# A change to a kernel

A Trainium2 kernel in Tile for eight cores. Each change is traced through the code before it is run; then its result is given, and at the end why.

## The inputs

From the reference program:

~~~python
D_MODEL = 2048
BATCH = 1
SEQ = 256
DEPTH = 1
CONV_WIDTH = D_MODEL // 2
DW_CONV_SIZE = 31
SG_WIDTH = D_MODEL // 2
SG_CHUNK = 128
SG_GROUPS = 8
SG_GROUP_DIM = SG_WIDTH // SG_GROUPS
N_HEADS = D_MODEL // 128
N_KV_GROUPS = 4
HEADS_PER_GROUP = N_HEADS // N_KV_GROUPS
HEAD_DIM = D_MODEL // 32
CMP_BLOCK = 32
CMP_STRIDE = 16
CMP_HIDDEN = 4 * HEAD_DIM
SLC_BLOCK = 64
SLC_TOP_N = 16
WINDOW = 512
NSA_Q_BLOCK = 64
D_FF = 5632
FFN_CONV_SIZE = 3
A_IN = 2 * CONV_WIDTH
B_IN = 2 * SG_WIDTH
Q_IN = N_HEADS * HEAD_DIM
KV_IN = 6 * N_KV_GROUPS * HEAD_DIM
NSA_GATE_IN = 3 * N_HEADS
MERGE_IN = 3 * D_MODEL
N_IN = A_IN + B_IN + Q_IN + KV_IN + NSA_GATE_IN + MERGE_IN
EPS = 1e-6
NEG = -1e30
FORCE = 1e4
kernel_name = "hybrid_conformer_gmlp_nsa_block"
~~~

The reference program's inputs, by name, type and shape, before any split over the cores:

~~~text
x: bfloat16 [1, 256, 2048]
norm_mix_pre: bfloat16 [1, 2048]
norm_mix_post: bfloat16 [1, 2048]
norm_ffn_pre: bfloat16 [1, 2048]
norm_ffn_post: bfloat16 [1, 2048]
w_in: bfloat16 [1, 2048, 12848]
conv_a_w: bfloat16 [1, 31, 1024]
conv_a_b: bfloat16 [1, 1024]
ln_a_g: bfloat16 [1, 1024]
ln_a_b: bfloat16 [1, 1024]
w_a_out: bfloat16 [1, 1024, 2048]
ln_b_g: bfloat16 [1, 1024]
ln_b_b: bfloat16 [1, 1024]
sg_w: bfloat16 [1, 8, 128, 128]
sg_b: bfloat16 [1, 8, 128]
w_b_out: bfloat16 [1, 1024, 2048]
cmp_pe_k: bfloat16 [1, 32, 64]
cmp_w1_k: bfloat16 [1, 32, 64, 256]
cmp_w2_k: bfloat16 [1, 256, 64]
cmp_pe_v: bfloat16 [1, 32, 64]
cmp_w1_v: bfloat16 [1, 32, 64, 256]
cmp_w2_v: bfloat16 [1, 256, 64]
w_c_out: bfloat16 [1, 1024, 2048]
w_o: bfloat16 [1, 2048, 2048]
w_up: bfloat16 [1, 2048, 11264]
ffn_conv_w: bfloat16 [1, 3, 11264]
ffn_conv_b: bfloat16 [1, 11264]
w_down: bfloat16 [1, 5632, 2048]
~~~

## The kernel

This version passes the check below.

~~~python
import concourse.bass as bass
import concourse.tile as tile
from concourse import mybir
BF = mybir.dt.bfloat16
F32 = mybir.dt.float32
I32 = mybir.dt.int32
ACTF = mybir.ActivationFunctionType
ALU = mybir.AluOpType
AX = mybir.AxisListType
ET = mybir.EngineType
GR = [list(range(8))]
C8 = ("core_a", "core_b", "hbm")
EPS = 1e-6
def input_shard_spec():
    return {
        "w_a_out": (None, None, C8),
        "w_b_out": (None, None, C8),
        "w_c_out": (None, None, C8),
        "w_o": (None, C8, None),
        "w_down": (None, None, C8),
        "sg_w": (None, C8, None, None),
        "sg_b": (None, C8, None),
        "conv_a_w": (None, None, C8),
        "conv_a_b": (None, C8),
        "ln_a_g": (None, C8),
        "ln_a_b": (None, C8),
        "ln_b_g": (None, C8),
        "ln_b_b": (None, C8),
        "norm_ffn_post": (None, C8),
        "cmp_w1_k": (None, C8, None, None),
        "cmp_w1_v": (None, C8, None, None),
        "cmp_pe_k": (None, C8, None),
        "cmp_pe_v": (None, C8, None),
    }
def kernel(tc, ins, outs):
    nc = tc.nc
    out = outs[0]
    V, S, G, T, SY = nc.vector, nc.scalar, nc.gpsimd, nc.tensor, nc.sync
    pid = SY.partition_id()
    pidv = V.partition_id()
    w_in = ins["w_in"][0]
    w_up = ins["w_up"][0]
    x = ins["x"][0]
    with tc.sbuf_pool(name="keep", bufs=1) as P, tc.psum_pool(name="ps", bufs=1) as PS:
        def kt(shape, dt, name):
            return P.tile(shape, dt, name=name)
        def b8(name):
            return P.tile([128, 4096], BF, name=name, tag="b8", bufs=5)
        def psA(shape, dt=F32):
            return PS.tile(shape, dt, name="psA", tag="psA", bufs=4)
        def psB(shape, dt=F32):
            return PS.tile(shape, dt, name="psB", tag="psB", bufs=2)
        def psC(shape, dt=F32):
            return PS.tile(shape, dt, name="psC", tag="psC", bufs=2)
        stg = kt([128, 8, 8], F32, "stg")
        KVg = kt([128, 8, 256], BF, "KVg")
        rcC = kt([64, 8, 60], BF, "rcC")
        rcH = kt([128, 8, 60], F32, "rcH")
        rcN = kt([128, 8, 12], F32, "rcN")
        Ag = kt([128, 8, 256], BF, "Ag")
        Bg = kt([128, 8, 256], BF, "Bg")
        Cg = kt([128, 8, 256], BF, "Cg")
        rcv = [kt([128, 8, 256], BF, f"rcv{h}") for h in range(2)]
        Hg = [kt([128, 8, 16, 16], BF, f"Hg{h}") for h in range(2)]
        X1g = [kt([128, 8, 2, 16], BF, f"X1g{h}") for h in range(2)]
        ac2 = [kt([128, 8, 128], BF, f"ac2{h}") for h in range(2)]
        acm = [kt([128, 4, 128], BF, f"acm{h}") for h in range(2)]
        act = [[rcv[0], KVg], [Ag, Bg]]
        stDg = [kt([128, 8, 1], F32, f"stDg{h}") for h in range(2)]
        Fg = [h[:].rearrange("p a b c -> p a (b c)") for h in Hg]
        shared = [stg, KVg, rcC, rcH, rcN, Ag, Bg, Cg, *rcv, *Hg, *X1g, *ac2, *acm, *stDg]
        xT = kt([128, 16, 256], BF, "xT")
        wxo = {n: kt([128, 8, 256], BF, f"w{n}o") for n in "bac"}
        wo = kt([128, 2, 2048], BF, "wo")
        ident = kt([128, 128], BF, "ident")
        identf = kt([128, 128], F32, "identf")
        ones = kt([128, 128], BF, "ones")
        mask01 = kt([128, 128], F32, "mask01")
        maskb = kt([128, 256], BF, "maskb")
        cmb = kt([128, 4, 15], F32, "cmb")
        cm01 = kt([128, 4, 15], F32, "cm01")
        prow0 = kt([47, 128], BF, "prow0")
        epsc = kt([128, 1], F32, "epsc")
        dum = kt([128, 1], F32, "dum")
        prow = kt([35, 128], BF, "prow")
        PW0 = kt([128, 16], F32, "PW0")
        PRM = kt([128, 35], F32, "PRM")
        fw = [kt([4, 704], BF, f"fw{h}") for h in range(2)]
        FPR = kt([128, 11, 4], F32, "FPR")
        xoT = kt([128, 16, 32], F32, "xoT")
        pbc = kt([128, 256], BF, "pbc")
        gt = kt([128, 3, 2, 256], BF, "gt")
        mg = [kt([128, 2, 128], BF, f"mg{i}") for i in range(2)]
        hist = kt([128, 11, 2], F32, "hist")
        corr = kt([128, 11, 2], F32, "corr")
        def rsqrt(pool, o, v, shape, name):
            b = pool.tile(shape, I32, name=f"{name}_b")
            t = pool.tile(shape, F32, name=f"{name}_t")
            V.tensor_scalar(b[:], v.bitcast(I32), -0.5, 1597463007.0, ALU.mult, ALU.add)
            y = b[:].bitcast(F32)
            for it in range(2):
                V.tensor_tensor(t[:], y, y, ALU.mult)
                V.scalar_tensor_tensor(t[:], t[:], -0.5, v, ALU.mult, ALU.mult)
                V.scalar_tensor_tensor(o, t[:], 1.5, y, ALU.add, ALU.mult)
                y = o
        def preload(f):
            S.activation(dum[:], epsc[:], f)
        def warm(n):
            p = psC([128, 128])
            for _ in range(n):
                T.matmul(p[:], ones[:], ones[:], start=True, stop=True)
        big = []
        DEPTH = 3
        def ld(o, i, throttle=True):
            d = SY.dma_start(out=o, in_=i)
            if throttle:
                if len(big) >= DEPTH:
                    tc.add_manual_dep(d.ins, big[-DEPTH].ins.name, mybir.DependencyInfo(mybir.DependencyClass.Sync, mybir.DependencyReason.DATA))
                big.append(d)
            return d
        def hold(load, after):
            tc.add_manual_dep(load.ins, after.ins.name, mybir.DependencyInfo(mybir.DependencyClass.Sync, mybir.DependencyReason.DATA))
        EA = tc.sbuf_pool(name="early", bufs=1)
        E = EA.__enter__()
        def et(shape, dt, name):
            return E.tile(shape, dt, name=name)
        MS = tc.manual_schedule()
        with MS, tc.collective(replica_groups=GR, shared_outs=[t[:] for t in shared], sems=28) as cc:
            sem_i = [0]
            def bcast(dst, src, pat, acquire, a2a=False, **kx):
                s = cc.sems[sem_i[0]]
                sem_i[0] += 1
                kw = dict(rearrange=pat) if a2a else dict(repeat=pat)
                inc = cc.remote_dma_broadcast_einops(dst, src, remote_sem=s, **kw, **kx)
                cc.wait_inc(s, inc, acquire=[acquire])
            AGP = "R p f -> S p R f"
            A2P = "R p S f -> S p R f"
            S.dma_start(out=prow0[0:16, :], in_=ins["norm_mix_pre"][0].rearrange("(a b) -> a b", b=128))
            S.dma_start(out=prow0[16:47, :], in_=ins["conv_a_w"][0])
            G.memset(identf[:], 1.0)
            G.affine_select(out=identf[:], in_=identf[:], pattern=[[-1, 128]], compare_op=ALU.is_equal, fill=0.0, base=0, channel_multiplier=1)
            V.memset(epsc[:], EPS)
            V.memset(ones[:], 1.0)
            preload(ACTF.Sqrt)
            V.tensor_copy(ident[:], identf[:])
            xtt = b8("xtt")
            xnn = b8("xnn")
            xt = [xtt[:, 2048 * i:2048 * i + 2048] for i in range(2)]
            for i in range(2):
                ld(xt[i], x[i * 128:(i + 1) * 128, :], False)
            def colload(t, t0, c0, n, parts=2):
                r = 16 // parts
                for h in range(parts):
                    ld(t[:, h * r:(h + 1) * r, t0:t0 + n], w_in[h * r * 128:(h + 1) * r * 128, bass.ds(c0, n)].rearrange("(k p) c -> p k c", p=128))
                    for _ in range(2 if h else 1):
                        if tiny:
                            ld(*tiny.pop(0), False)
            def w4(name):
                return et([128, 16, 128], BF, name)
            wKV, wQ, wV, wU, wG, wA = (w4(n) for n in ("wKV", "wQ", "wV", "wU", "wG", "wA"))
            wC = et([128, 16, 64], BF, "wC")
            wN = et([128, 2, 48], BF, "wN")
            w1t = et([64, 2, 4, 256], BF, "w1t")
            par = pid % 2
            grp = pid // 2
            kvc = grp * 64 + par * 512 + 5632
            perow = et([8, 64], BF, "perow")
            w2 = et([128, 2, 2, 64], BF, "w2")
            sgw = et([128, 128], BF, "sgw")
            brow = et([1, 384], BF, "brow")
            wM = [None] * 3
            wM_first = []
            def gload(j):
                t = b8(f"wM{j}")[:].rearrange("p (a b) -> p a b", b=256)
                for h in range(2):
                    d = ld(t[:, 8 * h:8 * h + 8], w_in[1024 * h:1024 * h + 1024, bass.ds(pid * 256 + 6704 + 2048 * j, 256)].rearrange("(k p) c -> p k c", p=128))
                    if j == 0 and h == 0:
                        wM_first.append(d)
                wM[j] = t
            tiny = [
                (prow[32:33, :], ins["conv_a_b"][:, :]),
                (prow[33:34, :], ins["ln_a_g"][:, :]),
                (prow[34:35, :], ins["ln_a_b"][:, :]),
                (prow[0:16, :], ins["norm_mix_post"][0].rearrange("(a b) -> a b", b=128)),
                (prow[16:32, :], ins["norm_ffn_pre"][0].rearrange("(a b) -> a b", b=128)),
                (brow[:, 0:128], ins["ln_b_g"][:, :]),
                (brow[:, 128:256], ins["ln_b_b"][:, :]),
                (brow[:, 256:384], ins["sg_b"][0]),
            ]
            for z, n in reversed(list(enumerate("kv"))):
                tiny.insert(5, (perow[4 * z:4 * z + 4, :], ins[f"cmp_pe_{n}"][0]))
            colload(wG, 0, pid * 128 + 1024, 128)
            colload(wA, 0, pid * 128, 128)
            colload(wC, 0, pid * 64 + 5120, 64, 1)
            ld(wN[:], w_in[bass.ds(pid * 256, 256), 6656:6704].rearrange("(j p) c -> p j c", p=128), False)
            colload(wKV, 0, kvc, 64, 1)
            colload(wKV, 64, kvc + 256, 64, 1)
            for z, n in enumerate("kv"):
                ld(w1t[:, z], ins[f"cmp_w1_{n}"][0].rearrange("l d h -> d l h"), False)
            for z, n in enumerate("kv"):
                tiny.append((w2[:, z], ins[f"cmp_w2_{n}"][0].rearrange("(t p) d -> p t d", p=128)))
            tiny.append((sgw[:], ins["sg_w"][0, 0]))
            colload(wV, 0, pid * 128 + 3072, 128)
            colload(wU, 0, pid * 128 + 2048, 128)
            colload(wQ, 0, pid * 128 + 4096, 128)
            ss = et([128, 4], F32, "ss")
            xn = [xnn[:, 2048 * i:2048 * i + 2048] for i in range(2)]
            rst = et([128, 2, 3], F32, "rst")
            hpr = et([128, 31], F32, "hpr")
            diag = et([128, 31, 128], BF, "diag")
            NP = 12
            DV = 14
            warm(40)
            S.activation(xn[0][:, 0:1024], xt[0][:, 0:1024], ACTF.Square, accum_out=ss[:, 0:1])
            V.scalar_tensor_tensor(xn[0][:, 1024:2048], xt[0][:, 1024:2048], 1.0, xt[0][:, 1024:2048], ALU.mult, ALU.mult, accum_out=ss[:, 1:2])
            V.tensor_tensor(rst[:, 0, 0:1], ss[:, 0:1], ss[:, 1:2], ALU.add)
            S.activation(rst[:, 0, 1:2], rst[:, 0, 0:1], ACTF.Sqrt, scale=1.0 / 2048, bias=epsc[:])
            pp0 = psC([128, 47], BF)
            T.transpose(pp0[:], prow0[:], ident[0:47, 0:47])
            V.reciprocal(rst[:, 0, 2:3], rst[:, 0, 1:2])
            S.activation(xn[1], xt[1], ACTF.Square, accum_out=ss[:, 2:3])
            S.activation(rst[:, 1, 1:2], ss[:, 2:3], ACTF.Sqrt, scale=1.0 / 2048, bias=epsc[:])
            wb = lambda a, n: PW0[:, a:a + n].unsqueeze(2).broadcast_to([128, n, 128])
            def xnorm(i, h):
                V.tensor_scalar(xn[i][:, 1024 * h:1024 * h + 1024], xt[i][:, 1024 * h:1024 * h + 1024], rst[:, i, 2:3], None, ALU.mult)
            def xtr(i, h):
                pts = []
                for u in range(2):
                    pt = psA([128, 4, 128], BF)
                    for k in range(4):
                        q = 8 * h + 4 * u + k
                        T.transpose(pt[:, k, :], xn[i][:, q * 128:(q + 1) * 128], ident[:])
                    pts.append(pt)
                return pts
            def xev(pt, i, q, eng):
                if eng == "v":
                    V.tensor_tensor(xT[:, q:q + 4, 128 * i:128 * i + 128], pt[:], wb(q, 4), ALU.mult)
                else:
                    for k in range(4):
                        S.activation(xT[:, q + k, 128 * i:128 * i + 128], pt[:, k, :], ACTF.Copy, scale=PW0[:, q + k:q + k + 1])
            xnorm(0, 0)
            V.tensor_copy(PW0[:], pp0[:, 0:16])
            xnorm(0, 1)
            V.tensor_scalar(hpr[:], pp0[:, 16:47], 0.5, None, ALU.mult)
            warm(10)
            a = xtr(0, 0)
            xev(a[0], 0, 0, "v")
            xev(a[1], 0, 4, "s")
            b = xtr(0, 1)
            V.reciprocal(rst[:, 1, 2:3], rst[:, 1, 1:2])
            xnorm(1, 0)
            xev(b[0], 0, 8, "v")
            xev(b[1], 0, 12, "s")
            xnorm(1, 1)
            warm(8)
            a = xtr(1, 0)
            xev(a[0], 1, 0, "v")
            xev(a[1], 1, 4, "s")
            b = xtr(1, 1)
            xev(b[0], 1, 8, "v")
            xev(b[1], 1, 12, "v")
            preload(ACTF.Gelu)
            xow = et([128, 2, 256], BF, "xow")
            V.tensor_copy(xow[:], xT[:, bass.ds(pidv * 2, 2), :])
            for k in range(NP):
                G.tensor_scalar(diag[:, 30 - k, :], ident[:], hpr[:, 30 - k:31 - k], None, ALU.mult)
            for k in range(DV, 31 - NP):
                V.tensor_scalar(diag[:, k, :], ident[:], hpr[:, k:k + 1], None, ALU.mult)
            G.memset(maskb[:], 0.0)
            G.affine_select(out=maskb[:, 128:256], in_=maskb[:, 128:256], pattern=[[-1, 128]], compare_op=ALU.is_ge, fill=-1e30, base=0, channel_multiplier=1)
            G.memset(mask01[:], 1.0)
            G.affine_select(out=mask01[:], in_=mask01[:], pattern=[[1, 128]], compare_op=ALU.is_ge, fill=0.0, base=0, channel_multiplier=-1)
            def mmT(ps, w, n=16):
                for k in range(n):
                    T.matmul(ps, w(k), xT[:, k, :], start=(k == 0), stop=(k == n - 1))
            def gate_mm(j, i, cs=(0, 1), pg=None, ks=(0, 16)):
                pg = pg or psA([128, 2, 128])
                for c in cs:
                    for k in range(*ks):
                        T.matmul(pg[:, c, :], wM[j][:, k, 128 * c:128 * c + 128], xT[:, k, 128 * i:128 * i + 128], start=(k == 0), stop=(k == 15))
                return j, i, cs, pg
            def gate_ev(j, i, cs, pg):
                c0, c1 = cs[0], cs[-1] + 1
                S.activation(gt[:, j, c0:c1, 128 * i:128 * i + 128], pg[:, c0:c1, :], ACTF.Tanh, scale=0.5)
            def gates(j, i, cs=(0, 1)):
                gate_ev(*gate_mm(j, i, cs))
            pa = [psA([128, 256]) for _ in range(2)]
            for i in range(2):
                for k in range(16):
                    T.matmul(pa[1][:, 128 * i:128 * i + 128], wG[:, k, :], xT[:, k, 128 * i:128 * i + 128], start=(k == 0), stop=(k == 15))
            tg = et([128, 256], F32, "tg")
            S.activation(tg[:], pa[1][:], ACTF.Tanh, scale=0.5)
            mmT(pa[0][:], lambda k: wA[:, k, :])
            hA = et([128, 286], BF, "hA")
            V.memset(hA[:, 0:30], 0.0)
            V.scalar_tensor_tensor(hA[:, 30:286], tg[:], 1.0, pa[0][:], ALU.add, ALU.mult)
            cacc = [et([128, 256], F32, f"cacc{q}") for q in range(2)]
            def vtaps(a, b):
                for k in range(a, b):
                    c = cacc[k % 2]
                    if k < 2:
                        V.tensor_scalar(c[:], hA[:, k:k + 256], hpr[:, k:k + 1], None, ALU.mult)
                    else:
                        V.scalar_tensor_tensor(c[:], hA[:, k:k + 256], hpr[:, k:k + 1], c[:], ALU.mult, ALU.add)
            vtaps(0, 5)
            pc = psA([64, 256])
            mmT(pc[:], lambda k: wC[:, k, :])
            sC = et([64, 8, 4, 15], BF, "sC")
            cv = pc[0:64, :].rearrange("p (n q l) -> p q l n", q=4, l=4)
            V.tensor_copy(sC[:, 0:4], cv[:, :, :, 0:15])
            S.copy(sC[:, 4:8], cv[:, :, :, 1:16])
            bcast(rcC[:], sC[:].rearrange("p s l n -> p s (l n)"), A2P, rcC[:], a2a=True)
            for i in range(2):
                for t, fill in ((cmb, -1e30), (cm01, 0.0)):
                    if i == 0:
                        G.memset(t[:], 0.0 if fill else 1.0)
                    G.affine_select(out=t[:, 2 * i:2 * i + 2, :], in_=t[:, 2 * i:2 * i + 2, :], pattern=[[0, 2], [-16, 15]], compare_op=ALU.is_ge, fill=fill, base=128 * i - 31, channel_multiplier=1)
            pp = psC([128, 35], BF)
            T.transpose(pp[:], prow[:], ident[0:35, 0:35])
            V.tensor_copy(PRM[:], pp[:])
            pw = lambda a, n=1: PRM[:, a:a + n]
            hgb = et([128, 2], F32, "hgb")
            V.tensor_scalar(hgb[:], pw(33, 2), 0.5, None, ALU.mult)
            vtaps(5, 9)
            pkv = psA([128, 256])
            mmT(pkv[:], lambda k: wKV[:, k, :])
            kvs = et([128, 256], BF, "kvs")
            S.copy(kvs[:], pkv[:])
            bcast(KVg[:], kvs[:], AGP, KVg[:])
            ppe = psC([64, 8], BF)
            T.transpose(ppe[:], perow[:], ident[0:8, 0:8])
            peT = et([64, 8], BF, "peT")
            V.tensor_copy(peT[:], ppe[:])
            png = psC([128, 2, 48])
            for i in range(2):
                for j in range(2):
                    T.matmul(png[:, i, :], xow[:, j, 128 * i:128 * i + 128], wN[:, j, :], start=(j == 0), stop=(j == 1))
            sN = et([128, 8, 2, 6], F32, "sN")
            V.tensor_copy(sN[:], png[:].rearrange("p i (s c) -> p s i c", s=8))
            bcast(rcN[:], sN[:].rearrange("p s i c -> p s (i c)"), A2P, rcN[:], a2a=True)
            vtaps(9, DV)
            V.scalar_tensor_tensor(cacc[0][:], cacc[0][:], pw(32), cacc[1][:], ALU.add, ALU.add)
            prw = psC([128, 384])
            T.matmul(prw[:], ones[0:1, :], brow[:], start=True, stop=True)
            brep = et([128, 384], BF, "brep")
            S.copy(brep[:], prw[:])
            gbc, bbc, sgb = (brep[:, 128 * q:128 * q + 128] for q in range(3))
            py = psA([128, 256])
            for k in range(DV, 31):
                T.matmul(py[:], diag[:, k, :], hA[:, k:k + 256], start=(k == DV), stop=(k == 30))
            yy = et([128, 2, 256], BF, "yy")
            V.tensor_tensor(yy[:, 0, :], py[:], cacc[0][:], ALU.add)
            V.tensor_tensor(yy[:, 1, :], yy[:, 0, :], yy[:, 0, :], ALU.mult)
            kk = et([128, 256], BF, "kk")
            vT = et([128, 256], BF, "vT")
            g2 = (pidv // 2) * 2
            for b in range(2):
                V.tensor_copy(kk[64 * b:64 * b + 64, :], KVg[0:64, bass.ds(g2 + b, 1), :].rearrange("p o t -> p (o t)"))
            for b in range(2):
                V.tensor_copy(vT[64 * b:64 * b + 64, :], KVg[64:128, bass.ds(g2 + b, 1), :].rearrange("p o t -> p (o t)"))
            pv = psA([128, 2, 128])
            gv = et([128, 2, 128], F32, "gv")
            stS = et([128, 2, 2, 2], F32, "stS")
            junk = et([128, 2, 128], F32, "junk")
            for i in range(2):
                for k in range(16):
                    T.matmul(pv[:, i, :], xT[:, k, 128 * i:128 * i + 128], wV[:, k, :], start=(k == 0), stop=(k == 15))
            for i in range(2):
                S.activation(gv[:, i, :], pv[:, i, :], ACTF.Gelu, accum_out=stS[:, 0, 1, i:i + 1])
            for i in range(2):
                V.scalar_tensor_tensor(junk[:, i, :], gv[:, i, :], 1.0, gv[:, i, :], ALU.mult, ALU.mult, accum_out=stS[:, 1, 1, i:i + 1])
            pm = psC([128, 2, 2])
            for s in range(2):
                for i in range(2):
                    T.matmul(pm[:, s, i:i + 1], yy[:, s, 128 * i:128 * i + 128], ones[:, 0:1], start=True, stop=True)
            V.tensor_copy(stS[:, :, 0, :], pm[:])
            bcast(stg[:], stS[:].rearrange("p s b i -> p (s b i)"), AGP, stg[:])
            ngt = et([128, 2, 6], F32, "ngt")
            V.tensor_reduce(ngt[:].rearrange("p i c -> p (i c)"), rcN[:].rearrange("p r f -> p f r"), AX.X, ALU.add)
            ph = psB([128, 4, 61])
            rc = rcC[:].rearrange("p (z g) (l n) -> p z g l n", z=2, l=4)
            for z in range(2):
                for t in range(2):
                    for l in range(4):
                        w = w1t[:, z, l, 128 * t:128 * t + 128]
                        T.matmul(ph[:, 2 * z + t, 0:60], w, rc[:, z, :, l, :], start=(l == 0), stop=(l == 3))
                    for l in range(4):
                        w = w1t[:, z, l, 128 * t:128 * t + 128]
                        T.matmul(ph[:, 2 * z + t, 60:61], w, peT[:, 4 * z + l:4 * z + l + 1], start=(l == 0), stop=(l == 3))
            hb = et([128, 4], F32, "hb")
            V.tensor_copy(hb[:], ph[:, :, 60])
            sH = et([128, 4, 2, 4, 15], F32, "sH")
            for a in range(4):
                e = V.tensor_scalar(sH[:, :, :, a, :], ph[:, a, 0:60].rearrange("p (g n) -> p g n", g=4).unsqueeze(2).broadcast_to([128, 4, 2, 15]), hb[:, a:a + 1], None, ALU.add)
                if a == 0:
                    sh0 = e
            bcast(rcH[:], sH[:].rearrange("p g d a n -> p (g d) (a n)"), A2P, rcH[:], a2a=True)
            gload(0)
            gload(1)
            gload(2)
            hold(wM_first[0], sh0)
            for n in "bac":
                ld(wxo[n][:], ins[f"w_{n}_out"][0].rearrange("(k p) c -> p k c", p=128))
            for k in range(2):
                wo_ld = ld(wo[:, k], ins["w_o"][0, 128 * k:128 * k + 128, :])
            pu = psA([128, 256])
            mmT(pu[:], lambda k: wU[:, k, :])
            gu = et([128, 256], F32, "gu")
            S.activation(gu[:], pu[:], ACTF.Gelu)
            preload(ACTF.Exp)
            R = et([128, 2, 2, 2], F32, "R")
            V.tensor_reduce(R[:].rearrange("p s b i -> p (s b i)"), stg[:].rearrange("p r f -> p f r"), AX.X, ALU.add)
            V.tensor_scalar(R[:], R[:], 1.0 / 1024, None, ALU.mult)
            vA = et([128, 2, 2], F32, "vA")
            V.scalar_tensor_tensor(vA[:], R[:, 0], -1.0, R[:, 0], ALU.mult, ALU.mult)
            V.scalar_tensor_tensor(vA[:], vA[:], EPS, R[:, 1], ALU.add, ALU.add)
            rm = et([128, 2, 2, 2], F32, "rm")
            rsqrt(E, rm[:, 0], vA[:], [128, 2, 2], "rA")
            V.scalar_tensor_tensor(rm[:, 1], R[:, 0], -1.0, rm[:, 0], ALU.mult, ALU.mult)
            S.activation(ngt[:], ngt[:], ACTF.Tanh, scale=0.5)
            V.tensor_scalar(ngt[:], ngt[:], 1.0, 0.5, ALU.add, ALU.mult)
            qs = et([128, 256], BF, "qs")
            qx = et([128, 256], BF, "qx")
            pq = psA([128, 256])
            mmT(pq[:], lambda k: wQ[:, k, :])
            S.mul(qs[:], pq[:], 0.125)
            for h in range(2):
                S.copy(qx[64 * h:64 * h + 64, :], qs[64 - 64 * h:128 - 64 * h, :])
            qd = lambda h, b: (qs if h == b else qx)[64 * b:64 * b + 64, :]
            rs = et([128, 2, 4], F32, "rs")
            nm = et([128, 2, 4], F32, "nm")
            cf = et([128, 2, 4], F32, "cf")
            pr = [et([128, 4, 128 * (i + 1)], BF, f"pr{i}") for i in range(2)]
            pT = [et([128, 4, i + 1, 128], BF, f"pT{i}") for i in range(2)]
            def scores(i, b):
                n = 128 * (i + 1)
                sc = psB([128, 2, n])
                T.matmul(sc[:], ident[:], maskb[:, 256 - n:256].unsqueeze(1).broadcast_to([128, 2, n]), start=True, stop=False)
                for h in range(2):
                    T.matmul(sc[:, h, :], qd(h, b)[:, 128 * i:128 * i + 128], kk[64 * b:64 * b + 64, 0:n], start=False, stop=(h == 1))
                V.tensor_reduce(nm[:, i, 2 * b:2 * b + 2], sc[:], AX.X, ALU.max, negate=True)
                for h in range(2):
                    u = 2 * b + h
                    S.activation(pr[i][:, u, :], sc[:, h, :], ACTF.Exp, bias=nm[:, i, u:u + 1], accum_out=rs[:, i, u:u + 1])
            def pscale(i):
                V.reciprocal(cf[:, i, :], rs[:, i, :])
                yield
                V.tensor_tensor(cf[:, i, :].rearrange("p (b h) -> p b h", b=2), cf[:, i, :].rearrange("p (b h) -> p b h", b=2), ngt[:, i, :].rearrange("p (h g) -> p g h", h=2)[:, 1:3, :], ALU.mult)
                yield
                for u in range(4):
                    V.tensor_scalar(pr[i][:, u, :], pr[i][:, u, :], cf[:, i, u:u + 1], None, ALU.mult)
                    yield
            def ptrans(i):
                ptp = psC([128, 4, i + 1, 128], BF)
                for u in range(4):
                    for z in range(i + 1):
                        T.transpose(ptp[:, u, z, :], pr[i][:, u, 128 * z:128 * z + 128], ident[:])
                (V.tensor_copy if i == 0 else S.copy)(pT[i][:], ptp[:])
            ptw = psC([128, 128], BF)
            T.transpose(ptw[:], sgw[:], ident[:])
            pvt = psC([128, 2, 128], BF)
            for z in range(2):
                T.transpose(pvt[:, z, :], vT[:, 128 * z:128 * z + 128], ident[:])
            pb = psA([128, 2, 2, 128])
            for s in range(2):
                for i in range(2):
                    T.matmul(pb[:, s, i, :], rm[:, s, 0, i:i + 1].broadcast_to([128, 128]), identf[:], start=True, stop=True)
            vh = et([128, 2, 128], F32, "vh")
            vb = et([128, 2, 128], BF, "vb")
            for i in range(2):
                G.tensor_scalar(vh[:, i, :], gv[:, i, :], rm[:, 0, 1, i:i + 1], rm[:, 1, 1, i:i + 1], ALU.mult, ALU.add)
            G.tensor_tensor(vh[:], vh[:], gbc.unsqueeze(1).broadcast_to([128, 2, 128]), ALU.mult)
            G.tensor_tensor(vb[:], vh[:], bbc.unsqueeze(1).broadcast_to([128, 2, 128]), ALU.add)
            hz = et([128, 4, 15], F32, "hz")
            V.tensor_reduce(hz[:].rearrange("p a n -> p (a n)"), rcH[:].rearrange("p r f -> p f r"), AX.X, ALU.add)
            th = et([128, 4, 15], F32, "th")
            S.activation(th[:], hz[:], ACTF.Tanh, scale=0.5)
            sgT = et([128, 128], BF, "sgT")
            V.tensor_tensor(sgT[:], ptw[:], mask01[:], ALU.mult)
            vt = et([128, 2, 128], BF, "vt")
            V.tensor_copy(vt[:], pvt[:])
            yc = et([128, 256], F32, "yc")
            V.tensor_tensor(yc[:], yy[:, 0, :], pb[:, 0].rearrange("p a b -> p (a b)"), ALU.mult)
            V.tensor_scalar(th[:], th[:], 1.0, 0.5, ALU.add, ALU.mult)
            V.tensor_tensor(yc[:], yc[:], pb[:, 1].rearrange("p a b -> p (a b)"), ALU.add)
            hs = et([128, 4, 15], F32, "hs")
            V.tensor_tensor(hs[:], th[:], hz[:], ALU.mult)
            tA = et([128, 256], F32, "tA")
            S.activation(tA[:], yc[:], ACTF.Tanh, scale=hgb[:, 0:1], bias=hgb[:, 1:2])
            ya = et([128, 256], F32, "ya")
            G.tensor_scalar(ya[:], yc[:], hgb[:, 0:1], hgb[:, 1:2], ALU.mult, ALU.add)
            scores(0, 0)
            hh = et([128, 4, 15], BF, "hh")
            V.tensor_copy(hh[:], hs[:])
            hl = et([128, 2, 15], BF, "hl")
            V.tensor_tensor(hl[:], hs[:, 0:2], hh[:, 0:2], ALU.subtract)
            scores(0, 1)
            g00 = gate_mm(0, 0, (0,))
            pkc = psC([64, 15])
            for t in range(2):
                for z, h_ in enumerate((hh, hl)):
                    T.matmul(pkc[:], w2[:, 0, t, :], h_[:, t, :], start=(t == 0 and z == 0), stop=(t == 1 and z == 1))
            pvc = psC([15, 64])
            for t in range(2):
                T.matmul(pvc[:], hh[:, 2 + t, :], w2[:, 1, t, :], start=(t == 0), stop=(t == 1))
            kcs = et([64, 1], F32, "kcs")
            V.tensor_reduce(kcs[:], pkc[:], AX.X, ALU.add)
            V.tensor_scalar(kcs[:], kcs[:], 1.0 / 15, None, ALU.mult)
            kc = et([64, 15], BF, "kc")
            V.tensor_scalar(kc[:], pkc[:], kcs[:], None, ALU.subtract)
            vc = et([15, 64], BF, "vc")
            S.copy(vc[:], pvc[:])
            gate_mm(0, 0, (1,), g00[3])
            aact = et([128, 256], BF, "aact")
            V.scalar_tensor_tensor(aact[:], tA[:], 1.0, ya[:], ALU.add, ALU.mult)
            bcast(Ag[:], aact[:], AGP, Ag[:])
            scc = psC([128, 2, 2, 15])
            for i in range(2):
                for h in range(2):
                    T.matmul(scc[:, i, h, :], qd(h, 0)[:, 128 * i:128 * i + 128], kc[:], start=True, stop=True)
            gate_ev(0, 0, (0, 1), g00[3])
            s1 = et([128, 4, 15], F32, "s1")
            m1 = et([128, 4], F32, "m1")
            e1 = et([128, 4, 15], F32, "e1")
            pcm = et([128, 4, 15], BF, "pcm")
            p0, p1 = pscale(0), pscale(1)
            nxt = lambda p: next(p, None)
            nxt(p0)
            V.tensor_tensor(s1[:], scc[:].rearrange("p i h n -> p (i h) n"), cmb[:], ALU.add)
            nxt(p0)
            V.tensor_reduce(m1[:], s1[:], AX.X, ALU.max)
            nxt(p0)
            V.tensor_tensor(s1[:], s1[:], m1[:].unsqueeze(2).broadcast_to([128, 4, 15]), ALU.subtract)
            S.activation(e1[:], s1[:], ACTF.Exp)
            for _ in range(4):
                nxt(p0)
            scores(1, 0)
            V.tensor_tensor(e1[:], e1[:], cm01[:], ALU.mult)
            V.tensor_reduce(m1[:], e1[:], AX.X, ALU.add)
            scores(1, 1)
            V.tensor_scalar(m1[:], m1[:], 1e-30, None, ALU.max)
            pf = psA([128, 2, 128])
            for i in range(2):
                T.matmul(pf[:, i, :], vb[:, i, :], sgT[:], start=True, stop=True)
            fs = et([128, 2, 128], F32, "fs")
            bact = et([128, 256], BF, "bact")
            gates(1, 0, (0,))
            V.reciprocal(m1[:], m1[:])
            V.tensor_tensor(fs[:], pf[:], sgb.unsqueeze(1).broadcast_to([128, 2, 128]), ALU.add)
            V.tensor_tensor(m1[:].rearrange("p (i h) -> p i h", i=2), m1[:].rearrange("p (i h) -> p i h", i=2), ngt[:].rearrange("p i (h g) -> p i g h", h=2)[:, :, 0, :], ALU.mult)
            V.tensor_tensor(bact[:], fs[:].rearrange("p a b -> p (a b)"), gu[:], ALU.mult)
            bcast(Bg[:], bact[:], AGP, Bg[:])
            V.tensor_tensor(pcm[:], e1[:], m1[:].unsqueeze(2).broadcast_to([128, 4, 15]), ALU.mult)
            ptrans(0)
            for _ in range(7):
                nxt(p1)
            gates(1, 0, (1,))
            ptc = psC([15, 4, 128], BF)
            for u in range(4):
                T.transpose(ptc[:, u, :], pcm[:, u, :], ident[:])
            pTc = et([15, 4, 128], BF, "pTc")
            V.tensor_copy(pTc[:], ptc[:])
            gates(2, 0, (0,))
            ptrans(1)
            gates(2, 0, (1,))
            gates(0, 1, (0,))
            po = psA([128, 256])
            for i in range(2):
                for h in range(2):
                    o = po[64 * h:64 * h + 64, 128 * i:128 * i + 128]
                    for b in range(2):
                        for z in range(i + 1):
                            T.matmul(o, vt[:, z, 64 * b:64 * b + 64], pT[i][:, 2 * b + h, z, :], start=(b == 0 and z == 0), stop=False)
                    T.matmul(o, vc[:], pTc[:, 2 * i + h, :], start=False, stop=True)
            oT = et([128, 256], BF, "oT")
            o_done = S.copy(oT[:], po[:])
            hold(wo_ld, o_done)
            bcast(Cg[:], oT[:], AGP, Cg[:])
            EA.__exit__(None, None, None)
            LA = tc.sbuf_pool(name="late", bufs=1, reuse_waits="tile")
            L = LA.__enter__()
            def lt(shape, dt, name, **k):
                return L.tile(shape, dt, name=name, **k)
            small = []
            xob = b8("xo")
            xo = xob[0:32, 0:2048]
            for i in range(2):
                small.append((xo[16 * i:16 * i + 16, :], x[bass.ds(pid * 16 + 128 * i, 16), :]))
            for h in range(2):
                small.append((fw[h][0:3, :], ins["ffn_conv_w"][0, :, bass.ds(pid * 704 + 5632 * h, 704)]))
                small.append((fw[h][3:4, :], ins["ffn_conv_b"][:, bass.ds(pid * 704 + 5632 * h, 704)]))
            small.append((pbc[:], ins["norm_ffn_post"][0].partition_broadcast(128)))
            wu = lt([128, 16, 1408], BF, "wu")
            wul = {}
            for tag, c0, o0, n, parts in (("ga", 0, 0, 448, 4), ("va", 5632, 768, 384, 4), ("gb", 448, 448, 256, 2), ("vb", 5632 + 384, 1152, 256, 2), ("vm", 5632 + 640, 704, 64, 1)):
                r = 16 // parts
                for q in range(parts):
                    wul[tag, q] = ld(wu[:, r * q:r * q + r, o0:o0 + n], w_up[128 * r * q:128 * r * (q + 1), bass.ds(pid * 704 + c0, n)].rearrange("(k p) c -> p k c", p=128))
                    if (tag, q) == ("ga", 3):
                        for _ in range(6):
                            ld(*small.pop(0), False)
                    elif tag == "va" and small:
                        ld(*small.pop(0), False)
            hold(wul["ga", 0], o_done)
            GI = {"a": 0, "b": 1, "c": 2}
            G_ = {"a": Ag, "b": Bg, "c": Cg}
            def branch_mm(i, n):
                p = psA([128, 2, 128])
                for c in range(2):
                    for k in range(8):
                        T.matmul(p[:, c, :], wxo[n][:, k, 128 * c:128 * c + 128], G_[n][:, k, 128 * i:128 * i + 128], start=(k == 0), stop=(k == 7))
                return p
            def branch_ev(i, n, p):
                m = lt([128, 2, 128], F32, f"m{n}", tag=f"m{n}", bufs=2)
                V.scalar_tensor_tensor(m[:], gt[:, GI[n], :, 128 * i:128 * i + 128], 1.0, p[:], ALU.add, ALU.mult)
                return m
            def branch_out(i, n):
                return branch_ev(i, n, branch_mm(i, n))
            sndb = b8("snd")
            snd = [sndb[:, 2048 * i:2048 * i + 2048].rearrange("p (s j t) -> p s j t", s=8, t=16) for i in range(2)]
            def wo_mm(i, jq):
                    p = psA([128, 4, 128])
                    for jj in range(4):
                        j = 4 * jq + jj
                        for k in range(2):
                            T.matmul(p[:, jj, :], wo[:, k, 128 * j:128 * j + 128], mg[i][:, k, :], start=(k == 0), stop=(k == 1))
                    return p
            def wo_ev(i, jq, p):
                dst = snd[i][:, :, 4 * jq:4 * jq + 4, :].rearrange("p s j t -> p j s t")
                src = p[:].rearrange("p j (s t) -> p j s t", s=8)
                if jq % 2 == 0:
                    return S.mul(dst, src, 0.5)
                else:
                    return V.tensor_scalar(dst, src, 0.5, None, ALU.mult)
            def wo_send(i):
                bcast(rcv[i][:], snd[i].rearrange("p s j t -> p s (j t)"), A2P, rcv[i][:], a2a=True)
            bc16 = lambda a: a.unsqueeze(2).broadcast_to([128, 16, 16])
            bcj = lambda a: a.unsqueeze(1).broadcast_to([128, 16, 16])
            st = [dict() for _ in range(2)]
            def sum_mm(i):
                st[i]["mx"] = mx = psB([128, 16, 16])
                for r in range(8):
                    T.matmul(mx[:].rearrange("p a b -> p (a b)"), ident[:], rcv[i][:, r, :], start=(r == 0), stop=(r == 7))
            def sum_ev(i):
                d = st[i]
                d["sq"] = sq = lt([128, 16, 16], BF, f"sq{i}")
                S.activation(sq[:], d["mx"][:], ACTF.Square)
                d["xw"] = xw = lt([128, 16, 16], F32, f"xw{i}")
                V.tensor_tensor(xw[:], d["mx"][:], bc16(pw(0, 16)), ALU.mult)
            def norm_sum(i):
                sum_mm(i)
                sum_ev(i)
            def stat_mm(i, n):
                p = psC([128, 16])
                for j in range(16):
                    T.matmul(p[:], ones[:], st[i][n][:, j, :], start=(j == 0), stop=(j == 15))
                st[i]["p" + n] = p
            def rstd(i, n, name):
                r = lt([128, 16], F32, name)
                q = lt([128, 16], F32, name + "q")
                S.activation(r[:], st[i]["p" + n][:], ACTF.Sqrt, scale=1.0 / 2048, bias=epsc[:])
                V.reciprocal(q[:], r[:])
                return q
            def norm_post(i):
                d = st[i]
                r1 = rstd(i, "sq", f"r1{i}")
                d["x1"] = x1 = lt([128, 16, 16], F32, f"x1{i}")
                V.tensor_tensor(x1[:], d["xw"][:], bcj(r1[:]), ALU.mult)
                V.tensor_tensor(x1[:], x1[:], xoT[:, :, 16 * i:16 * i + 16], ALU.add)
                d["sq2"] = sq2 = lt([128, 16, 16], BF, f"sq2{i}")
                S.activation(sq2[:], x1[:], ACTF.Square)
                d["hw"] = hw = lt([128, 16, 16], F32, f"hw{i}")
                (V if i == 0 else G).tensor_tensor(hw[:], x1[:], bc16(pw(16, 16)), ALU.mult)
            def norm_pre(i):
                d = st[i]
                r2 = rstd(i, "sq2", f"r2{i}")
                h2 = lt([128, 16, 16], BF, f"h2{i}")
                e = V.tensor_tensor(h2[:], d["hw"][:], bcj(r2[:]), ALU.mult)
                if i == 0:
                    hold(wul["gb", 1], e)
                bcast(Hg[i][:].rearrange("p r j t -> p r (j t)"), h2[:].rearrange("p j t -> p (j t)"), AGP, Hg[i][:])
            def send_x1(i):
                d = st[i]
                x1b = lt([128, 8, 32], BF, f"x1b{i}")
                S.copy(x1b[:], d["x1"][:].rearrange("p (s j) t -> p s (j t)", s=8))
                bcast(X1g[i][:].rearrange("p r j t -> p r (j t)"), x1b[:], A2P, X1g[i][:], a2a=True)
            m = {}
            def half_ba(i):
                m[i] = branch_out(i, "a")
                b = branch_out(i, "b")
                V.tensor_tensor(m[i][:], m[i][:], b[:], ALU.add)
            def half_c(i):
                c = branch_out(i, "c")
                V.tensor_tensor(mg[i][:], c[:], m[i][:], ALU.add)
            half_ba(0)
            gates(0, 1, (1,))
            half_c(0)
            gates(1, 1, (0,))
            for jq in range(4):
                e = wo_ev(0, jq, wo_mm(0, jq))
            hold(wul["va", 0], e)
            wo_send(0)
            gates(1, 1, (1,))
            gates(2, 1)
            preload(ACTF.Sqrt)
            norm_sum(0)
            pxo = psC([128, 16, 32], BF)
            for k in range(16):
                T.transpose(pxo[:, k, :], xo[:, 128 * k:128 * k + 128], ident[0:32, 0:32])
            V.tensor_copy(xoT[:], pxo[:])
            pfw = psA([128, 11, 4], BF)
            for h in range(2):
                for j in range(5):
                    T.transpose(pfw[:, 5 * h + j, :], fw[h][:, 128 * j:128 * j + 128], ident[0:4, 0:4])
                T.transpose(pfw[64 * h:64 * h + 64, 10, :], fw[h][:, 640:704], ident[0:4, 0:4])
            stat_mm(0, "sq")
            a1 = branch_mm(1, "a")
            norm_post(0)
            b1 = branch_mm(1, "b")
            stat_mm(0, "sq2")
            c1 = branch_mm(1, "c")
            m[1] = branch_ev(1, "a", a1)
            b = branch_ev(1, "b", b1)
            V.tensor_tensor(m[1][:], m[1][:], b[:], ALU.add)
            norm_pre(0)
            c = branch_ev(1, "c", c1)
            V.tensor_tensor(mg[1][:], c[:], m[1][:], ALU.add)
            V.tensor_copy(FPR[:, 0:5], pfw[:, 0:5])
            V.tensor_copy(FPR[0:64, 10:11], pfw[0:64, 10:11])
            V.tensor_scalar(FPR[:, 5:10], pfw[:, 5:10], 0.5, None, ALU.mult)
            V.tensor_scalar(FPR[64:128, 10:11], pfw[64:128, 10:11], 0.5, None, ALU.mult)
            for jq in range(4):
                e = wo_ev(1, jq, wo_mm(1, jq))
            hold(wul["vb", 1], e)
            wo_send(1)
            send_x1(0)
            wd = [b8(f"wd{q}")[:].rearrange("p (r j c) -> p r j c", r=8, c=256) for q in range(2)]
            wde = b8("wde")
            wd2 = wde[:, 0:2048].rearrange("p (r c) -> p r c", c=256)
            wdm = wde[:, 2048:3072].rearrange("p (q c) -> p q c", c=256)
            wdn = ins["w_down"][0]
            for q in range(2):
                for r in range(8):
                    ld(wd[q][:, r], wdn[704 * r + 256 * q:704 * r + 256 * q + 256, :].rearrange("(j p) c -> p j c", p=128), r % 4 == 0)
            wv = wdn.rearrange("(r q) c -> q r c", q=704)
            ld(wd2, wv[512:640])
            for r in range(8):
                ld(wdm[16 * r:16 * r + 16], wdn[704 * r + 640:704 * r + 704, :].rearrange("(q p) c -> p q c", p=16), False)
            fsl = lambda h, j, a: FPR[:, 5 * h + j, a:a + 1]
            def up_mm(i, j, gap=None):
                p = [psA([128, 128]) for _ in range(2)]
                for h in range(2):
                    if h and gap:
                        gap()
                    for k in range(16):
                        w = wu[:, k, 768 * h + 128 * j:768 * h + 128 * j + 128]
                        T.matmul(p[h][:], w, Hg[i][:, :, k, :], start=(k == 0), stop=(k == 15))
                return p
            def mix_mm(i):
                p = psA([128, 128])
                for k in range(16):
                    T.matmul(p[:], wu[:, k, 640:768], Hg[i][:, :, k, :], start=(k == 0), stop=(k == 15))
                return p
            side = [iter(())]
            def tick():
                next(side[0], None)
            def tap0(y, p, f, hd):
                S.activation(y, p, ACTF.Identity, bias=f(3), scale=f(2))
                if hd is not None:
                    S.copy(hd, p[:, 126:128])
            def tap12(y, p, f, c):
                V.scalar_tensor_tensor(y[:, 1:128], p[:, 0:127], f(1), y[:, 1:128], ALU.mult, ALU.add)
                tick()
                V.scalar_tensor_tensor(y[:, 2:128], p[:, 0:126], f(0), y[:, 2:128], ALU.mult, ALU.add)
                tick()
                if c is not None:
                    G.tensor_tensor(y[:, 0:2], y[:, 0:2], c, ALU.add)
            def up_conv(i, j, p, mid=None):
                y = [lt([128, 128], F32, f"y{h}", tag=f"y{h}", bufs=5) for h in range(2)]
                for h in range(2):
                    tap0(y[h][:], p[h][:], lambda a: fsl(h, j, a), hist[:, 5 * h + j, :] if i == 0 else None)
                for h in range(2):
                    tap12(y[h][:], p[h][:], lambda a: fsl(h, j, a), corr[:, 5 * h + j, :] if i == 1 else None)
                    if h == 0 and mid:
                        mid()
                return y, lt([128, 128], F32, "t", tag="t", bufs=5)
            def up_act(y, t, o):
                S.activation(t[:], y[0][:], ACTF.Tanh, scale=0.5)
                V.scalar_tensor_tensor(t[:], t[:], 1.0, y[0][:], ALU.add, ALU.mult)
                tick()
                V.tensor_tensor(o, t[:], y[1][:], ALU.mult)
                tick()
            def mix_conv(i, p):
                y = lt([128, 128], F32, "ym", tag="ym", bufs=2)
                f = lambda a: FPR[:, 10, a:a + 1]
                tap0(y[:], p[:], f, hist[:, 10, :] if i == 0 else None)
                tap12(y[:], p[:], f, corr[:, 10, :] if i == 1 else None)
                t = lt([128, 2, 128], F32, "tm", tag="tm", bufs=2)
                return y, t
            def mix_act(i, y, t):
                S.activation(t[64:128, 0, :], y[0:64, :], ACTF.Tanh, scale=0.5)
                S.copy(t[64:128, 1, :], y[0:64, :])
                V.scalar_tensor_tensor(t[64:128, 0, :], t[64:128, 0, :], 1.0, t[64:128, 1, :], ALU.add, ALU.mult)
                tick()
                am = lt([128, 128], BF, "am", tag="am", bufs=2)
                V.tensor_tensor(am[64:128, :], t[64:128, 0, :], y[64:128, :], ALU.mult)
                bcast(acm[i][:], am[64:128, :], "R (q p) f -> S (R p) q f", acm[i][:], sizes={"p": 16})
            ats = {}
            def finish(i, j, y, t):
                if j == "m":
                    mix_act(i, y, t)
                    return
                if j == 4:
                    at = lt([128, 128], BF, "at4", tag="at4", bufs=2)
                    up_act(y, t, at[:])
                    bcast(ac2[i][:], at[:], AGP, ac2[i][:])
                    return
                if j % 2 == 0:
                    ats[i, j // 2] = lt([128, 2, 128], BF, "at", tag="at", bufs=3)
                at = ats[i, j // 2]
                up_act(y, t, at[:, j % 2, :])
                if j % 2 == 1:
                    bcast(act[i][j // 2][:], at[:].rearrange("p j t -> p (j t)"), AGP, act[i][j // 2][:])
            x1t = []
            x1ps = [lt([128, 2, 8, 16], BF, f"x1p{i}") for i in range(2)]
            def x1_tokens(i):
                x1p = x1ps[i]
                px = psC([128, 256], BF)
                for j in range(2):
                    T.transpose(px[:, 128 * j:128 * j + 128], x1p[:, j].rearrange("p r t -> p (r t)"), ident[:])
                t = lt([128, 256], F32, f"x1t{i}")
                S.copy(t[:], px[:])
                x1t.append(t)
            order = [0, 1, 2, 3, "m", 4]
            pend = []
            def up_tile(i, j, mid=None, flush=1, gap=None, half=None):
                p = mix_mm(i) if j == "m" else up_mm(i, j, gap)
                if mid:
                    mid()
                y, t = mix_conv(i, p) if j == "m" else up_conv(i, j, p, half)
                while len(pend) >= flush:
                    finish(*pend.pop(0))
                pend.append((i, j, y, t))
            def second_norm():
                norm_pre(1)
                send_x1(1)
            up_tile(0, 0, None, 9)
            up_tile(0, 1, lambda: stat_mm(1, "sq"), 9, lambda: norm_sum(1), lambda: norm_post(1))
            up_tile(0, 2, lambda: stat_mm(1, "sq2"), 1, None, second_norm)
            up_tile(0, 3)
            for j in ("m", 4):
                up_tile(0, j)
            finish(*pend.pop())
            f0, f1 = FPR[:, :, 0], FPR[:, :, 1]
            ctmp = lt([128, 11], F32, "ctmp")
            V.tensor_tensor(corr[:, :, 1], f0, hist[:, :, 1], ALU.mult)
            V.tensor_tensor(ctmp[:], f1, hist[:, :, 1], ALU.mult)
            V.tensor_tensor(corr[:, :, 0], f0, hist[:, :, 0], ALU.mult)
            V.tensor_tensor(corr[:, :, 0], corr[:, :, 0], ctmp[:], ALU.add)
            for i in range(2):
                G.tensor_copy(x1ps[i][:], X1g[i][:].rearrange("p r j t -> p j r t"))
            def down(i):
                p = psB([128, 256])
                first = [True]
                def mm(l, r, last=False):
                    T.matmul(p[:], l, r, start=first[0], stop=last)
                    first[0] = False
                for q in range(2):
                    a = act[i][q][:].rearrange("p r (j t) -> p r j t", j=2)
                    for r in range(8):
                        for j in range(2):
                            mm(a[:, r, j, :], wd[q][:, r, j, :])
                for q in range(4):
                    mm(acm[i][:, q, :], wdm[:, q, :])
                for r in range(8):
                    mm(ac2[i][:, r, :], wd2[:, r, :], r == 7)
                stD = lt([128, 1], F32, f"stD{i}")
                jk = lt([128, 256], F32, f"jk{i}")
                S.activation(jk[:], p[:], ACTF.Square, accum_out=stD[:])
                bcast(stDg[i][:], stD[:], AGP, stDg[i][:])
                z = lt([128, 256], F32, f"z{i}")
                V.tensor_tensor(z[:], p[:], pbc[:], ALU.mult)
                return z
            def down_rstd():
                b = lt([128, 1], I32, "rDb")
                q = lt([128, 4], F32, "rDq")
                v, t = q[:, 0:1], q[:, 1:2]
                V.tensor_reduce(v, stDg[0][:].rearrange("p r s -> p s r"), AX.X, ALU.add)
                yield
                V.tensor_scalar(v, v, 1.0 / 2048, EPS, ALU.mult, ALU.add)
                yield
                V.tensor_scalar(b[:], v.bitcast(I32), -0.5, 1597463007.0, ALU.mult, ALU.add)
                yield
                y = b[:].bitcast(F32)
                for it in range(2):
                    V.tensor_tensor(t, y, y, ALU.mult)
                    yield
                    V.scalar_tensor_tensor(t, t, -0.5, v, ALU.mult, ALU.mult)
                    yield
                    V.scalar_tensor_tensor(q[:, 2 + it:3 + it], t, 1.5, y, ALU.add, ALU.mult)
                    yield
                    y = q[:, 2 + it:3 + it]
                rD0.append(y)
            rD0 = []
            def down_out(i, z):
                if i == 0:
                    r = rD0[0]
                else:
                    rD = lt([128, 3], F32, f"rD{i}")
                    V.tensor_reduce(rD[:, 0:1], stDg[i][:].rearrange("p r s -> p s r"), AX.X, ALU.add)
                    S.activation(rD[:, 1:2], rD[:, 0:1], ACTF.Sqrt, scale=1.0 / 2048, bias=epsc[:])
                    V.reciprocal(rD[:, 2:3], rD[:, 1:2])
                    r = rD[:, 2:3]
                fb = lt([128, 256], BF, f"fb{i}")
                V.scalar_tensor_tensor(fb[:], z[:], r, x1t[i][:], ALU.mult, ALU.add)
                n = 128 if i == 0 else 64
                for a in range(0, 128, n):
                    bcast(Fg[i][a:a + n], fb[a:a + n], AGP, Fg[i][a:a + n])
                    SY.dma_start(out=out[0, 128 * i + a:128 * i + a + n, :].rearrange("t (r c) -> t r c", r=8), in_=Fg[i][a:a + n])
            up_tile(1, 0)
            up_tile(1, 1, lambda: x1_tokens(0))
            up_tile(1, 2, lambda: x1_tokens(1))
            up_tile(1, 3)
            finish(*pend.pop())
            z0 = down(0)
            up_tile(1, "m")
            side[0] = down_rstd()
            up_tile(1, 4)
            finish(*pend.pop())
            for _ in side[0]:
                pass
            preload(ACTF.Sqrt)
            down_out(0, z0)
            down_out(1, down(1))
            LA.__exit__(None, None, None)
~~~

## The check

Each version is built for the chip and then run in the instruction-level simulator with its race detector on. The run must end, and the outputs must be finite and agree with the reference within bounds. A version can fail by a data race, a semaphore race, a deadlock, NaN or inf, wrong values, a read of memory that it has not written, or a refusal by the build. The simulator fills memory that was never written with NaN and refuses most reads of bytes that still belong to an earlier tile. Tile gives a tile its slot at its first write; tiles of one tag take their slots in the order in which the code first writes them, while other ready work may be reordered; a deadlock over slots is found when the kernel is built. The race detector takes semaphore waits and drains, with what follows from them, as order. Queue order serves between TensorE's matmuls and transposes, except in the row-tile case below; on another engine it does not order a compute instruction's write after an earlier compute instruction's read, whatever the distance. It also counts as data races, when nothing orders them, two engines on one PSUM bank and 32-partition quadrant, reads included; two matmuls from different row tiles of one tiling mode into one bank and quadrant; and two Pool instructions in which different Q7 cores both read or both write the same 16 partitions, the cores being counted from each operand's start partition. A wait on an engine's compute instruction covers its earlier compute instructions. Most reads of SBUF or PSUM bytes last written under another tensor's name are refused, padding included.

## Change 1, to the kernel above

~~~diff
--- before.py
+++ after.py
@@ -596,7 +596,7 @@
                 r = 16 // parts
                 for q in range(parts):
                     wul[tag, q] = ld(wu[:, r * q:r * q + r, o0:o0 + n], w_up[128 * r * q:128 * r * (q + 1), bass.ds(pid * 704 + c0, n)].rearrange("(k p) c -> p k c", p=128))
-                    if (tag, q) == ("ga", 3):
+                    if (tag, q) == ("ga", 2):
                         for _ in range(6):
                             ld(*small.pop(0), False)
                     elif tag == "va" and small:
@@ -677,7 +677,7 @@
                 h2 = lt([128, 16, 16], BF, f"h2{i}")
                 e = V.tensor_tensor(h2[:], d["hw"][:], bcj(r2[:]), ALU.mult)
                 if i == 0:
-                    hold(wul["gb", 1], e)
+                    hold(wul["gb", 0], e)
                 bcast(Hg[i][:].rearrange("p r j t -> p r (j t)"), h2[:].rearrange("p j t -> p (j t)"), AGP, Hg[i][:])
             def send_x1(i):
                 d = st[i]
@@ -698,7 +698,7 @@
             gates(1, 1, (0,))
             for jq in range(4):
                 e = wo_ev(0, jq, wo_mm(0, jq))
-            hold(wul["va", 0], e)
+            hold(wul["ga", 3], e)
             wo_send(0)
             gates(1, 1, (1,))
             gates(2, 1)
~~~

### Trace

1. Hunks in order.
 - Hunk 1: `("ga", 3)` becomes `("ga", 2)`. The six `ld(*small.pop(0), False)` calls now sit after the third `ga` piece. They touch `xo` (tag b8) and `fw[0]`, `fw[1]` on the SY queue.
 - Hunk 2: `hold(wul["gb", 1], e)` becomes `hold(wul["gb", 0], e)`, where `e` is the DVE write of `h2` for i=0.
 - Hunk 3: `hold(wul["va", 0], e)` becomes `hold(wul["ga", 3], e)`, where `e` is the last `wo_ev(0, 3)`.
 - No shape, tag, PSUM bank or remote semaphore index is edited.

2. Keys and list lengths. `ga` has parts=4, so q runs 0..3, r=4, and `("ga", 3)` is `wu[:, 12:16, 0:448]`. `gb` has parts=2, so `("gb", 0)` exists. `small` has 2 `xo` rows, 2×2 `fw` pieces and 1 `pbc`, which is 7. After ga2 six are popped and `pbc` remains. At ga3 the first test is false and `tag == "va"` is false, so nothing is popped. At va0 the `elif` pops `pbc`; at va1..3 `small` is empty. No pop hits an empty list.

3. New SY order: ga0 (waits for `o_done`), ga1, ga2, xo, xo, fw0 w, fw0 b, fw1 w, fw1 b, ga3 (waits for `wo_ev(0,3)`), va0, pbc, va1..3, gb0 (waits for `h2[0]`), gb1, vb0, vb1 (waits for `wo_ev(1,3)`), vm, then the `wd` loads. A wait stalls the issuing sequencer, so everything behind ga3 is issued after that event.

4. Could ga3's wait close a cycle? `wo_ev(0,3)` has jq odd, so it runs on V. It needs `wo_mm(0,3)`, which reads `wo` and `mg[0]`. `wo` comes from `wo_ld`, before ga0 in SY order. `mg[0]` comes from `half_ba(0)` and `half_c(0)`, which read `wxo` (loaded before `wo`), `gt`, and `Ag`, `Bg`, `Cg`. Those broadcasts are coded before the `wu` loads. The gates placed between use `wM[0]` and `wM[1]`, also loaded earlier. No instruction ahead of `e` on T, S or V reads `wu`, `pbc` or `wd`. No edge runs back to ga3 or to anything behind it.

5. Could slots close one? The b8 tag has 5 buffers: xtt, xnn, wM0, wM1, wM2, then xo, snd, wd0, wd1, wde. `xo` is still first written before `snd`, whose first write is `wo_ev(0,0)`. `xo` takes xtt's slot, whose readers `xnorm` ended long before. If the `xo` loads stood behind ga3, `snd` would follow a write waiting on `snd` itself; with the pops at ga2 they stand ahead of it. That order question closes on the first hunk.

6. Could gb0's wait close one? `h2[0]` needs `hw`, `r2`, `x1`, and so `rcv[0]`, `xoT` and PRM. `rcv[0]` is sent by `wo_send(0)`, which needs only `snd[0]`. `xoT` comes from the two `xo` loads, issued before ga3. T reaches `stat_mm(0, "sq2")` past the `pfw` transposes, which read `fw`; all four pieces are ahead of ga3. `a1`, `b1`, `c1` use `wxo`. First readers of `wu` are in `up_tile(0, 0)`, coded after `norm_pre(0)`. `pbc`, behind ga3, is read only in `down`. No cycle.

7. Whether the remote sends might queue on SY: the code does not print the issuing engine. In the printed passing order gb1 already waits on `h2[0]`, whose `rcv[0]` send is coded after all `wu` loads; a send or wait on SY behind those loads would already be stuck. gb0 relies on that same chain, while ga3's chain needs only broadcasts coded before ga0.

8. Throttle: each big load depends on `big[-3]`, so ga3 on ga0, va0 on ga1, gb0 on va1, gb1 on va2. All point backwards in SY order.

9. Did a moved hold protect bytes? va0 lost its direct wait, but ga3 ahead of it on SY carries that wait; likewise gb1 behind gb0. Reuse of the early bytes is covered by `reuse_waits="tile"` on `wu`, and ga0 still has `o_done`. `wu` readers wait on each piece through tile dependencies. `fw` and `xo` moving earlier write bytes without pending readers: `fw` is a keep tile with this as its first write, and `xo` waits for xtt's readers.

10. Weighing: the effects are later ga3 and gb0 and earlier small loads. The riskiest access is ga3's wait on an instruction coded later; it closes because `wo_ev(0,3)` depends only on loads ahead of ga3, with `xo` popped at `("ga", 2)`. No fault was found; a pass is forecast.

Verdict before the run: it passes the check (chance of passing: 93 in 100).

### Result

The version passed the check.

## Why change 1 passed

A near version deadlocked:

~~~text
concourse.bass_interp.DeadlockException: Deadlock detected!
Tile psA_1183 (needed by I-1184, InstMatmult from kernel.py::280) is waiting for a slot of tag 'psA' (without tag= or offset=, a tile's tag is its name) of pool 'ps' (bufs=4); all of that tag's slots are held by psA_1141, psA_1151, psA_1161, psA_1171.
If the tiles on a line above must be live at the same time, raise bufs= for their tag or give some of them another tag.
Core 0, ins I-1028, InstDMACopy from kernel.py::115 deadlocked waiting for instruction I-1180, InstTensorScalarPtr from kernel.py::634 to complete in instruction I-1028
[cut]
~~~

From that version to this one:

~~~diff
--- before.py
+++ after.py
@@ -597,5 +597,5 @@
                 for q in range(parts):
                     wul[tag, q] = ld(wu[:, r * q:r * q + r, o0:o0 + n], w_up[128 * r * q:128 * r * (q + 1), bass.ds(pid * 704 + c0, n)].rearrange("(k p) c -> p k c", p=128))
-                    if (tag, q) == ("ga", 3):
+                    if (tag, q) == ("ga", 2):
                         for _ in range(6):
                             ld(*small.pop(0), False)
~~~

The easiest place to break is `hold(wul["ga", 3], e)`. It makes a load wait for `wo_ev(0, 3)`, a write of `snd`, and every later load on SY stands behind it. Tag b8 has `bufs=5`, and `xo` is first written before `snd`, so `snd` gets its slot only after the first `xo` load has given `xo` its own. What keeps this sound is `if (tag, q) == ("ga", 2):`, which puts both `xo` loads, with the four `fw` loads, ahead of `ga` 3. `wo_ev(0, 3)` then needs only loads issued before the one that waits for it.

The near version differs only there. With `("ga", 3)` the `xo` loads follow the waiting load, so `snd` waits for `xo`, `xo` for the held load, and that load for `wo_ev(0, 3)`, the last `snd[0]` write. The message fits: I-1028, a DMA copy, waits for I-1180, an `InstTensorScalarPtr` from line 634, which, counted on from the hunk that starts at line 596, is `V.tensor_scalar(dst, src, 0.5, None, ALU.mult)`. All four psA slots are held by tiles numbered ten apart, as one `wo_mm` tile, its eight matmuls and its evacuation make, so they are the four `wo_mm(0, jq)` results and I-1180 is the evacuation at jq 3. These evacuations cannot run, so the next psA tile finds no slot. By the check's text a deadlock over slots is found when the kernel is built, so the near version never ran. The deciding rule, slots of a tag granted in first-write order, comes from the check's text.

On a chip. No chip run of this version is shown, and a pass in the simulator leaves that open.

The trace in hindsight. The forecast was right. Step 5 decided it: it named the order `xo` before `snd` and the pops at `ga` 2 that keep it, and the near version's deadlock bears it out. Steps 3, 4 and 6 supply the SY order and show no edge back to the held loads. The counts hold: 7 small loads, six popped at `ga` 2, `pbc` at `va` 0; the throttle pairs are right. Step 7 noted that the issuing engine of the broadcasts is not printed and argued from the order that had already passed; the pass agrees with it.

To carry over. When a load is made to wait on a later instruction, list what that instruction needs, including slots of a shared tag granted in first-write order, and check that every load it depends on is issued before the waiting one on the same queue.
